# A change to a kernel

A Trainium2 kernel in Tile for eight cores. Each change is traced through the code before it is run; then its result is given, and at the end why.

## The inputs

From the reference program:

~~~python
D_MODEL = 1024
BATCH = 1
SEQ = 512
DEPTH = 2
MEM_LEN = 256
HEAD_DIM = 64
N_SB_HEADS = 8
N_FOX_HEADS = 8
N_MEM_HEADS = 4
MEM_HEAD_DIM = 128
SB_W = N_SB_HEADS * HEAD_DIM
FOX_W = N_FOX_HEADS * HEAD_DIM
MEM_W = N_MEM_HEADS * MEM_HEAD_DIM
N_BRANCH = 3
IN_W = 3 * SB_W + 3 * FOX_W + N_FOX_HEADS + MEM_W
D_FF = ((8 * D_MODEL // 3 + 127) // 128) * 128
Q_BLOCK = 128
RMS_EPS = 1e-6
kernel_name = 'hybrid_sb_fox_mem_macaron'
_drawn_inputs = setup_float32
def setup_float32(seed: int = 0) -> dict:
    key = jax.random.key(0)
    ks = jax.random.split(key, 32)
    L = DEPTH
    def w(k, shape, fan_in):
        return jax.random.normal(k, shape, jnp.float32) * (fan_in ** -0.5)
    def gain(k, shape):
        return 1.0 + 0.05 * jax.random.normal(k, shape, jnp.float32)
    return {
        'x': jax.random.normal(ks[0], (BATCH, SEQ, D_MODEL), jnp.float32),
        'mem': jax.random.normal(ks[1], (BATCH, MEM_LEN, D_MODEL), jnp.float32),
        'ffn1_pre_g': gain(ks[2], (L, D_MODEL)),
        'ffn1_post_g': gain(ks[3], (L, D_MODEL)),
        'ffn1_w_gate': w(ks[4], (L, D_MODEL, D_FF), D_MODEL),
        'ffn1_w_up': w(ks[5], (L, D_MODEL, D_FF), D_MODEL),
        'ffn1_w_down': w(ks[6], (L, D_FF, D_MODEL), D_FF),
        'mix_pre_g': gain(ks[7], (L, D_MODEL)),
        'mix_post_g': gain(ks[8], (L, D_MODEL)),
        'w_in': w(ks[9], (L, D_MODEL, IN_W), D_MODEL),
        'b_forget': 2.0 + 0.5 * jax.random.normal(ks[10], (L, N_FOX_HEADS), jnp.float32),
        'mem_norm_g': gain(ks[11], (D_MODEL,)),
        'w_mem_kv': w(ks[12], (L, D_MODEL, 2 * MEM_W), D_MODEL),
        'w_gate': w(ks[13], (L, D_MODEL, N_BRANCH * D_MODEL), D_MODEL),
        'b_gate': 0.02 * jax.random.normal(ks[14], (L, N_BRANCH * D_MODEL), jnp.float32),
        'w_br_sb': w(ks[15], (L, SB_W, D_MODEL), SB_W),
        'w_br_fox': w(ks[16], (L, FOX_W, D_MODEL), FOX_W),
        'w_br_mem': w(ks[17], (L, MEM_W, D_MODEL), MEM_W),
        'w_out': w(ks[18], (L, D_MODEL, D_MODEL), D_MODEL),
        'ffn2_pre_g': gain(ks[19], (L, D_MODEL)),
        'ffn2_post_g': gain(ks[20], (L, D_MODEL)),
        'ffn2_w_gate': w(ks[21], (L, D_MODEL, D_FF), D_MODEL),
        'ffn2_w_up': w(ks[22], (L, D_MODEL, D_FF), D_MODEL),
        'ffn2_w_down': w(ks[23], (L, D_FF, D_MODEL), D_FF),
    }
def setup_float32(seed=0):
    import zlib
    import numpy as np
    out = dict(_drawn_inputs(seed))
    spreads = {}
    factors = {'mem_norm_g': 5.854, 'b_gate': 7.169}
    for name, (base, spread) in spreads.items():
        noise = np.random.default_rng([zlib.crc32(name.encode()), seed]).standard_normal(out[name].shape)
        drawn = base * np.exp(spread * noise) if base else spread * noise
        out[name] = __import__('jax').numpy.asarray(drawn.astype(out[name].dtype))
    for name, factor in factors.items():
        out[name] = (out[name] * factor).astype(out[name].dtype)
    return out
def setup_inputs():
    return {k: jnp.asarray(v).astype(jnp.bfloat16) for k, v in setup_float32(0).items()}
~~~

## The kernel

This version passes the check below. Parts that the changes do not touch are left out, as marked.

~~~python
# ... lines 1 to 3 stand in the diff
from concourse import mybir
AF = mybir.ActivationFunctionType
ALU = mybir.AluOpType
AX = mybir.AxisListType
BF = mybir.dt.bfloat16
F32 = mybir.dt.float32
ET = mybir.EngineType
GROUPS = [list(range(8))]
CORES = ("core_a", "core_b", "hbm")
HID = 352
HT = (128, 128, 96)
# ... lines 15 to 20 stand in the diff
    return {
        "ffn1_w_gate": col, "ffn1_w_up": col, "ffn1_w_down": row,
        "ffn2_w_gate": col, "ffn2_w_up": col, "ffn2_w_down": row,
        "w_br_sb": col, "w_br_fox": col, "w_br_mem": col,
        "w_out": row,
    }
def _constants():
# ... lines 28 to 35 left out
    neg_one = -np.ones((128, 128), np.float32)
    spread = np.zeros((128, 128), np.float32)
    spread[:8] = (np.arange(8)[:, None] == (b // 16))
    packed = np.concatenate([ident, tri_incl, mask_fox, mask_sb, keep_sb, neg_tri, neg_one, spread], 1)
# ... lines 40 to 55 stand in the diff
        s.n, s.succ, s.done, s.path = len(self.steps), [], None, 0.0
        for d in s.deps:
# ... lines 58 to 122 stand in the diff
    packed, same = _constants()
    packed_d = nc.inline_tensor(packed, name="cpacked")
    same_d = nc.inline_tensor(same, name="csame")
    pid = nc.partition_id()
    plan = Planner(dict(ps=8, t512=8, F=4, uc=2, hid=4, G=4, oa=4, S=4, wt=4, PT=3, pn=3, pm=4))
    def PE(cols, fn, deps, **k):
        return plan.add("PE", cols * 0.00053 + 0.02, fn, deps, **k)
    def DV(dur, fn, deps, **k):
        return plan.add("DVE", dur, fn, deps, **k)
    def AC(dur, fn, deps, **k):
# ... lines 133 to 138 stand in the diff
        tc.sbuf_pool(name="act", bufs=4) as ap,
        tc.sbuf_pool(name="persist", bufs=1) as hp,
        tc.psum_pool(name="ps", bufs=8) as pp,
        tc.manual_schedule(engines={ET.PE, ET.DVE, ET.Activation, ET.Pool, ET.SP}),
    ):
        def ps(dt=F32):
            return pp.tile([128, 512 if dt == F32 else 1024], dt, name="ps", tag="ps")
        last_pe = [None]
        def mm(dst, lhsT, rhs, s, e):
            last_pe[0] = nc.tensor.matmul(dst, lhsT, rhs, start=s, stop=e)
        def transpose(dst, src):
            nc.tensor.transpose(dst, src, ident)
        nc.scalar.preload_act_table_set("natural_log_exp_and_others")
        XC = {0: ap.tile([128, 1024], BF, name="xc0", tag="t512", bufs=8)}
# ... lines 153 to 155 left out
        g0 = cp.tile([128, 1024], BF, name="g0")
        nc.scalar.dma_start(out=g0[:], in_=ins["ffn1_pre_g"][0:1, :].partition_broadcast(128).rearrange("p a b -> p (a b)"))
        G = cp.tile([128, 128], F32, name="G")
# ... lines 159 to 172 left out
        def small_loads():
            for q in range(8):
                nc.gpsimd.dma_start(
                    out=XR[q * 16:q * 16 + 16, :, :],
                    in_=ins["x"][0].rearrange("(c s i) d -> i c s d", c=NC, i=16)[:, :, bass.ds(pid, 1), q * 128:(q + 1) * 128]
                    .rearrange("i c s d -> i c (s d)"))
            for i, n in enumerate(gnames):
                nc.gpsimd.dma_start(out=graw[:, i, :, :], in_=ins[n].rearrange("l (q e) -> q l e", q=8))
            nc.gpsimd.dma_start(out=G[:], in_=same_d[:, :])
# ... lines 182 to 187 stand in the diff
            def fn():
                for dst, src in dmas():
                    d = nc.sync.dma_start(out=dst, in_=src)
                    if pace and last_pe[0] is not None:
                        tc.add_manual_dep(
                            d.ins, last_pe[0].ins.name,
                            mybir.DependencyInfo(mybir.DependencyClass.Sync, mybir.DependencyReason.DATA),
                            reason="pace the weight loads")
            s = plan.add("SP", max(0.6, dur * (2.0 if pace else 1.0)), fn, deps, lat=2.2, name=name, rank=rank)
# ... lines 197 to 204 stand in the diff
                t["u"] = wp.tile([128, 8 * HID + 32], BF, name=f"wu{l}{f}", tag="wu", bufs=2)
                t["d"] = wp.tile([128, 3, 1024], BF, name=f"wd{l}{f}", tag="wd", bufs=2)
                for x in "gu":
                    nc.gpsimd.memset(t[x][:, 8 * HID:], 0.0)
                W[l, f] = t
            a = PL(0.3, alloc, deps, lat=0.1)
# ... lines 211 to 226 stand in the diff
            t["qm"] = wqm = wp.tile([128, 8, 128], BF, name=f"wqm{l}")
            t["ga"] = wga = wp.tile([128, 8, 3, 128], BF, name=f"wga{l}")
            t["mk"] = wmk = wp.tile([128, 8, 192], BF, name=f"wmk{l}")
            t["br"] = wbr = wp.tile([128, 3, 4, 128], BF, name=f"wbr{l}")
            t["o"] = wo = wp.tile([128, 1024], BF, name=f"wo{l}")
            braw = wp.tile([128, 4], BF, name=f"braw{l}")
# ... lines 233 to 254 stand in the diff
                for rr in range(0, 8, 4):
                    r["br"].append(load(128 * 512, lambda b=b, n=n, rr=rr: [
                        (wbr[q * 16:(q + 1) * 16, b, :, :],
                         ins[n][l, q * 64:(q + 1) * 64, :].rearrange("(c p) f -> p c f", p=16)) for q in range(rr, rr + 4)], short=True))
            r["o"] = [load(128 * 2048, lambda: [(wo[:], ins["w_out"][l])])]
        memraw = wp.tile([128, 2, 1024], BF, name="memraw")
        mg = wp.tile([128, 1024], BF, name="mg")
        gains = cp.tile([128, 6, 2, 128], BF, name="gains")
        def gain(i):
            pt = ps()
            mm(pt[:, 0:256], spread[0:8, :], graw[:, i, :, :].rearrange("p l e -> p (l e)"), True, True)
            nc.vector.tensor_scalar(gains[:, i, :, :].rearrange("p l e -> p (l e)"), pt[:, 0:256],
                                    0.5 if i in (1, 5) else 1.0, None, op0=ALU.mult)
        H = [hp.tile([128, 128], F32, name=f"H{c}") for c in range(NC)]
        MH = [hp.tile([128, 1], F32, name=f"MH{c}") for c in range(NC)]
        U = [hp.tile([128, 8, 8, 16], BF, name=f"U{c}") for c in range(NC)]
# ... lines 271 to 277 stand in the diff
            cell = {}
            def ld():
                if c:
                    XC[c] = ap.tile([128, 1024], BF, name=f"xc{c}", tag="t512", bufs=8)
                    nc.sync.dma_start(out=XC[c][:], in_=ins["x"][0, c * 128:(c + 1) * 128, :])
            d = [plan.add("SP", 0.8, ld, (), lat=2.0, acq="t512", rank=(250.0, 150.0, 140.0)[c - 1]) if c else PL(0.01, ld, (), lat=3.4, acq="t512")]
            def sq():
                cell["j"] = ap.tile([128, 1024], BF, name="fj", tag="F")
                cell["st"] = ap.tile([128, 3], F32, name="st0", bufs=12)
                nc.scalar.activation(cell["j"][:], XC[c][:], AF.Square, accum_out=cell["st"][:, 0:1])
                act_ln(cell["st"][:, 1:2], cell["st"][:, 0:1], bias=eps[:], scale=1.0 / 1024)
                nc.scalar.activation(cell["st"][:, 2:3], cell["st"][:, 1:2], AF.Exp, scale=-0.5)
            s = AC(1.4, sq, d, acq="F", rel="F")
# ... lines 291 to 298 stand in the diff
                if h == 0:
                    cell["p"] = ps(BF)
                for k in range(4 * h, 4 * h + 4):
                    transpose(cell["p"][:, k * 128:(k + 1) * 128], cell["u"][:, k * 128:(k + 1) * 128])
# ... lines 303 to 316 stand in the diff
            h = PL(0.4, lambda: nc.gpsimd.tensor_copy(H[c][:], XR[:, c, :]), [small], rank=-20)
            def sq():
                cell["j"] = ap.tile([128, 128], F32, name="junk")
                cell["st"] = ap.tile([128, 1], F32, name="sti", bufs=12)
                nc.vector.scalar_tensor_tensor(cell["j"][:], XR[:, c, :], 1.0, XR[:, c, :], op0=ALU.mult, op1=ALU.mult, accum_out=cell["st"][:])
            s = DV(0.25, sq, [small], rank=-20)
            def g():
                cell["p"] = ps()
                mm(cell["p"][:, 0:1], G[:], cell["st"][:], True, True)
            m = PE(128, g, [s], acq=1, rank=-20)
            e = DV(0.1, lambda: nc.vector.tensor_copy(MH[c][:], cell["p"][:, 0:1]), [m], rel=1, rank=-20)
            return [h, e]
        holder = {}
        first_sems = [16]
        def exchange(c, F, deps, post, pre):
            cell = holder[c] = {}
            third = post[0] == 1
            def rs():
                with tc.collective(replica_groups=GROUPS, shared_outs=[FR[c][:], U[c][:]] + ([OA[c][:]] if third else []), shared_ins=[F()[:]], sems=first_sems.pop() if first_sems else 3 if third else 2, stream=f"s{c}") as cc:
                    cell["cc"] = cc
                    r = cc.sems[-1]
                    inc = cc.remote_dma_broadcast_einops(
                        FR[c][:], F()[:], remote_sem=r,
                        reduce="R (S i) (j e) -> S (j i) e", sizes=dict(i=16, j=8), op=ALU.add)
                    cc.wait_inc(r, inc, acquire=[FR[c][:]], acquire_for_writing=[F()[:]])
            s = PL(0.8, rs, deps, lat=4.3, rel="F")
# ... lines 343 to 356 stand in the diff
                n = 3
                def hw():
                    nc.vector.scalar_tensor_tensor(cell["j"][:], H[c][:], 2.0, cell["w"][:], op0=ALU.mult, op1=ALU.mult, accum_out=cell["st"][:, 1:2])
# ... lines 360 to 366 stand in the diff
            sg = PE(256, g, last, acq=1)
            def r1():
                cell["r"] = ap.tile([128, 4], F32, name="r", bufs=12)
                act_ln(cell["r"][:, 0:1], cell["p"][:, 0:1], bias=eps[:])
                nc.scalar.activation(cell["r"][:, 1:2], cell["r"][:, 0:1], AF.Exp, scale=-0.5)
            if pre is not None:
# ... lines 373 to 382 left out
                sh = DV(0.22, lambda: nc.vector.scalar_tensor_tensor(
                    H[c][:], cell["w"][:], cell["r"][:, 1:2], H[c][:], op0=ALU.mult, op1=ALU.add), [s1, sm])
                def r2():
                    act_ln(cell["r"][:, 2:3], MH[c][:], bias=eps[:])
                    nc.scalar.activation(cell["r"][:, 3:4], cell["r"][:, 2:3], AF.Exp, scale=-0.5)
# ... lines 388 to 403 stand in the diff
                        U[c][:].rearrange("p r k i -> p r (k i)"), cell["us"][:], remote_sem=cc.sems[-2], repeat="R p f -> S p R f")
                    cc.wait_inc(cc.sems[-2], inc, acquire=[U[c][:]], acquire_for_writing=[cell["us"][:]])
                return [PL(0.2, ag, [se], lat=2.7)]
            s1 = AC(0.4, r1, [sg], rel=1)
# ... lines 408 to 410 left out
            sh = DV(0.22, hb, [s1])
            full = U[c][:].rearrange("p r k i -> p (r k i)")
            def ag():
                cc = cell["cc"]
                inc = cc.remote_dma_broadcast_einops(
                    full.rearrange("p (j f) -> p j f", j=8), cell["hb"][:], remote_sem=cc.sems[-2],
                    repeat="R (j i) f -> S (R i) j f", sizes=dict(i=16))
                cc.wait_inc(cc.sems[-2], inc, acquire=[U[c][:]], acquire_for_writing=[cell["hb"][:]])
            sa = PL(0.2, ag, [sh], lat=2.6)
# ... lines 420 to 480 stand in the diff
                cell = {}
                def sq(t=t, cell=cell):
                    j = ap.tile([128, 1024], BF, name="fj", tag="F")
                    st = cell["st"] = ap.tile([128, 3], F32, name="st0", bufs=12)
# ... lines 485 to 491 stand in the diff
                    if t == 0:
                        mtc["mt"] = cp.tile([128, 8, 256], BF, name="mt", tag="gm")
                    cell["p"] = ps(BF)
                    for k in range(8):
                        transpose(cell["p"][:, k * 128:(k + 1) * 128], memraw[:, t, k * 128:(k + 1) * 128])
                p = PE(1024, tr, [s] + gdep + ev, acq=1)
                def e(h, t=t, cell=cell):
# ... lines 499 to 505 stand in the diff
                wmk = W[l]["mk"]
                cell = {}
                def kp(l=l, wmk=wmk, cell=cell):
                    cell["p"] = ps()
# ... lines 510 to 515 left out
                def e1(l=l, cell=cell):
                    nc.vector.tensor_copy(KM[l][:], cell["p"][:, 0:256])
                    nc.vector.tensor_copy(VM[l][:].rearrange("p t c -> p (t c)"), cell["p"][:, 256:384])
# ... lines 519 to 532 left out
        def mixer(c, l, udep, memdep):
            cell = {"nmm": 1}
            t = W[l]
            wl = WL[l]
            cols = slice(c * 128, c * 128 + 128)
            nk = (c + 1) * 128
# ... lines 539 to 544 left out
            def ev1():
                nc.vector.tensor_scalar(QS[l][:, cols], cell["pq"][0:64, 0:128], 0.125, None, op0=ALU.mult)
            def ev2():
                nc.scalar.copy(KS[l][:, cols], cell["pq"][0:64, 128:256])
                nc.scalar.mul(QF[l][0:64, cols], cell["pq"][64:128, 0:128], 0.125)
            def ev3():
# ... lines 551 to 557 stand in the diff
                cell["uc"] = ap.tile([128, 8, 8, 16], BF, name="uc", bufs=2)
                nc.vector.tensor_copy(cell["uc"][:], U[c][:].rearrange("p r k i -> p k r i"))
            s = DV(0.35, ucopy, udep, acq="uc")
            def pv():
                cell["pv"] = ps()
                for k in range(8):
                    mm(cell["pv"][:, 0:129], cell["uc"][:, k, :, :].rearrange("p r i -> p (r i)"), t["v"][:, k, 0:129], k == 0, k == 7)
            p = PE(1040, pv, [s] + wl["v"], acq=1, rel="uc")
            def f1():
                cell["fl"] = ap.tile([128, 4], F32, name="fl", bufs=12)
                nc.scalar.activation(cell["fl"][:, 0:1], cell["pv"][:, 128:129], AF.Exp, scale=-1.0, bias=t["nb"][:, 0:1])
            s = AC(0.2, f1, [p] + wl["nb"])
            def f2():
                a = cell["fl"]
                nc.vector.tensor_scalar(a[:, 0:1], a[:, 0:1], 1e18, None, op0=ALU.min)
                nc.vector.tensor_scalar(a[:, 1:2], cell["pv"][:, 128:129], -1.0, t["nb"][:, 0:1], op0=ALU.mult, op1=ALU.add)
            s2 = DV(0.2, f2, [s])
            sv = DV(0.2, lambda: nc.vector.tensor_copy(V[l][:, c, :], cell["pv"][:, 0:128]), [p, s2], rel=1)
# ... lines 576 to 603 left out
                cell["pm"] = ps()
# ... lines 605 to 607 left out
            def evm():
                cell["qm"] = ap.tile([128, 128], BF, name="qm", bufs=6)
# ... lines 610 to 630 left out
            def z2():
                z = cell["z2"] = ps()
                S = cell["S"]
# ... lines 634 to 644 left out
            def softmax(key, n, scale, p, tag):
                st = {}
                def m1():
                    st["t"] = ap.tile([128, 4], F32, name="smt", bufs=12)
# ... lines 649 to 651 left out
                def m2():
                    st["e"] = ap.tile([128, 512], F32, name="pe", tag="t512", bufs=8)
                    nc.scalar.activation(st["e"][:, 0:n], cell[key][:, 0:n], AF.Exp, bias=st["t"][:, 1:2], scale=scale, accum_out=st["t"][:, 2:3])
                s = AC(0.15 + n * 0.00085, m2, [s], rel=1, acq="t512")
                def m3():
                    nc.vector.reciprocal(st["t"][:, 3:4], st["t"][:, 2:3])
                    cell[key + "p"] = ap.tile([128, 512 if tag == "pn" else 256], BF, name=tag, bufs=3 if tag == "pn" else 4)
# ... lines 659 to 665 left out
            sfx = softmax("zf", nk, 1.0, p, "pn")
            def zm():
                cell["zm"] = ps()
                mm(cell["zm"][:, 0:256], cell["qm"][:], KM[l][:], True, True)
            p = PE(256, zm, [sqm] + memdep, acq=1)
# ... lines 671 to 686 stand in the diff
                    mm(po[0:64, 0:128], V[l][:, kb, 0:64], cell["wt"][:, kb * 128:(kb + 1) * 128], kb == 0, kb == c)
                for kb in range(c + 1):
                    mm(po[0:64, 128:256], V[l][:, kb, 64:128], cell["PT"][:, kb * 128:(kb + 1) * 128], kb == 0, kb == c)
                for kb in range(2):
                    mm(po[0:64, 256:384], VM[l][:, kb, :], cell["PT"][:, nk + kb * 128:nk + (kb + 1) * 128], kb == 0, kb == 1)
# ... lines 692 to 711 left out
            sg = []
# ... lines 713 to 742 left out
            ev = two_banks(c, cell, lambda h: [(cell["acc"][:], t["o"][:, h * 512:(h + 1) * 512])], [s] + wl["o"])
            return (lambda: cell["F"]), ev
        load_ffn(0, 1, pace=False)
        gdep = []
        gpe = {}
        for i in range(6):
            def gm(i=i):
                gpe[i] = ps()
                mm(gpe[i][:, 0:256], spread[0:8, :], graw[:, i, :, :].rearrange("p l e -> p (l e)"), True, True)
            p = PE(256, gm, [small], acq=1, rank=-20)
# ... lines 753 to 771 stand in the diff
            if l == 0:
# ... lines 773 to 783 stand in the diff
            if l == 0:
                load_ffn(1, 2, deps=done)
        total = plan.run()
        print("planned", total)
~~~

## The check

Each version is built for the chip and then run in the instruction-level simulator with its race detector on. The run must end, and the outputs must be finite and agree with the reference within bounds. A version can fail by a data race, a semaphore race, a deadlock, NaN or inf, wrong values, a read of memory that it has not written, or a refusal by the build. The simulator fills memory that was never written with NaN and refuses most reads of bytes that still belong to an earlier tile. Tile gives a tile its slot at its first write; tiles of one tag take their slots in the order in which the code first writes them, while other ready work may be reordered; a deadlock over slots is found when the kernel is built.

## Change 1, to the kernel above

~~~diff
--- before.py
+++ after.py
@@ -1,3 +1,5 @@
+import heapq
+import random
 import ml_dtypes
 import numpy as np
 import concourse.bass as bass
@@ -15,6 +17,7 @@
 NEG = -1.0e30
 NC = 4
 SKEW = 5.0
+TRIALS = 1
 def input_shard_spec():
     col = (None, None, CORES)
     row = (None, CORES, None)
@@ -40,16 +43,16 @@
     same = (a % 16 == b % 16).astype(np.float32) / 1024.0
     return packed.astype(ml_dtypes.bfloat16), same.astype(np.float32)
 class Step:
-    __slots__ = ("eng", "dur", "fn", "deps", "acq", "rel", "lat", "succ", "path", "n", "done", "name", "rank", "pri")
+    __slots__ = ("eng", "dur", "fn", "deps", "acq", "rel", "lat", "succ", "path", "n", "done", "name", "rank", "stage")
 class Planner:
     def __init__(self, limits):
         self.steps = []
         self.limits = dict(limits)
-        self.bonus = 0.0
+        self.stage = ("all", None)
     def add(self, eng, dur, fn, deps=(), acq=0, rel=0, lat=0.2, name="", rank=0.0):
         s = Step()
         s.eng, s.dur, s.fn, s.lat, s.name, s.rank = eng, dur, fn, lat, name, rank
-        s.pri = self.bonus
+        s.stage = self.stage
         s.acq = {"ps": acq} if isinstance(acq, int) and acq else dict.fromkeys(acq.split(), 1) if acq else {}
         s.rel = {"ps": rel} if isinstance(rel, int) and rel else dict.fromkeys(rel.split(), 1) if rel else {}
         s.deps = [d for d in deps if d is not None]
@@ -58,65 +61,100 @@
             d.succ.append(s)
         self.steps.append(s)
         return s
+    def simulate(self, pri):
+        order = []
+        left = [len(s.deps) for s in self.steps]
+        at = [0.0] * len(self.steps)
+        ready = {}
+        for s in self.steps:
+            if not s.deps:
+                ready.setdefault(s.eng, []).append(s)
+        free = {}
+        have = dict(self.limits)
+        events = [0.0]
+        t = 0.0
+        rels = []
+        end_all = 0.0
+        while len(order) < len(self.steps):
+            t = heapq.heappop(events)
+            while events and events[0] <= t + 1e-9:
+                t = heapq.heappop(events)
+            while rels and rels[0][0] <= t + 1e-9:
+                for k in heapq.heappop(rels)[2].items():
+                    have[k[0]] += k[1]
+            for eng in sorted(ready):
+                if eng == "NONE":
+                    for s in list(ready[eng]):
+                        if at[s.n] <= t + 1e-9:
+                            ready[eng].remove(s)
+                            order.append((t, s))
+                            for k, v in s.rel.items():
+                                have[k] += v
+                    continue
+                if free.get(eng, 0.0) > t + 1e-9:
+                    continue
+                best = None
+                for s in ready[eng]:
+                    if at[s.n] <= t + 1e-9 and (best is None or pri[s.n] > pri[best.n]):
+                        if all(have[k] >= v for k, v in s.acq.items()):
+                            best = s
+                if best is None:
+                    continue
+                s = best
+                ready[eng].remove(s)
+                order.append((t, s))
+                for k, v in s.acq.items():
+                    have[k] -= v
+                end = t + s.dur
+                free[eng] = end
+                heapq.heappush(events, end)
+                if s.rel:
+                    when = end + (s.lat if eng == "POOL" else 0.15)
+                    heapq.heappush(rels, (when, s.n, s.rel))
+                    heapq.heappush(events, when)
+                done = end + s.lat
+                end_all = max(end_all, done)
+                for x in s.succ:
+                    left[x.n] -= 1
+                    at[x.n] = max(at[x.n], done)
+                    if not left[x.n]:
+                        ready.setdefault(x.eng, []).append(x)
+                        heapq.heappush(events, at[x.n])
+            if not events:
+                return 1e9, order
+        return end_all, order
     def run(self):
         for s in reversed(self.steps):
             s.path = s.dur + s.lat + max((x.path for x in s.succ), default=0.0)
-        for s in self.steps:
-            s.pri += s.path + s.rank
-        left = {s.n: len(s.deps) for s in self.steps}
-        at = {}
-        waiting = {}
-        ready = {s.n: 0.0 for s in self.steps if not s.deps}
-        free = {}
-        rels = []
-        t, have = 0.0, dict(self.limits)
-        remaining = len(self.steps)
-        while remaining:
-            for when, n in [x for x in rels if x[0] <= t + 1e-9]:
-                for k, v in n.items():
-                    have[k] += v
-                rels.remove((when, n))
-            picked = True
-            while picked:
-                picked = False
-                by_eng = {}
-                for n, when in ready.items():
-                    s = self.steps[n]
-                    if when <= t + 1e-9 and free.get(s.eng, 0.0) <= t + 1e-9:
-                        if any(have[k] < v for k, v in s.acq.items()):
-                            continue
-                        b = by_eng.get(s.eng)
-                        if b is None or (s.pri, -s.n) > (b.pri, -b.n):
-                            by_eng[s.eng] = s
-                for s in sorted(by_eng.values(), key=lambda s: -s.pri):
-                    if any(have[k] < v for k, v in s.acq.items()):
-                        continue
-                    picked = True
-                    remaining -= 1
-                    del ready[s.n]
-                    for k, v in s.acq.items():
-                        have[k] -= v
-                    s.fn()
-                    end = t + s.dur
-                    free[s.eng] = end
-                    if s.rel:
-                        rels.append((end + (s.lat if s.eng == "POOL" else 0.15), s.rel))
-                    s.done = end + s.lat
-                    for x in s.succ:
-                        left[x.n] -= 1
-                        at[x.n] = max(at.get(x.n, 0.0), s.done)
-                        if not left[x.n]:
-                            ready[x.n] = at[x.n]
-            nxt = [w for w in ready.values() if w > t + 1e-9]
-            nxt += [w for w in free.values() if w > t + 1e-9]
-            nxt += [w for w, _ in rels if w > t + 1e-9]
-            if remaining:
-                t = min(nxt)
+        base = [s.path + s.rank for s in self.steps]
+        rng = random.Random(1)
+        stages = sorted({s.stage for s in self.steps})
+        best = None
+        cur = {}
+        for k in stages:
+            cur[k] = SKEW * (NC - 1 - k[1]) if k[1] is not None else 0.0
+        noise = [0.0] * len(self.steps)
+        for trial in range(TRIALS):
+            c, nz = dict(cur), noise
+            if trial:
+                if rng.random() < 0.5:
+                    for k in rng.sample(stages, 3):
+                        c[k] += rng.gauss(0, 4.0)
+                else:
+                    nz = list(noise)
+                    for _ in range(25):
+                        nz[rng.randrange(len(nz))] += rng.gauss(0, 6.0)
+            total, order = self.simulate([base[s.n] + c[s.stage] + nz[s.n] for s in self.steps])
+            if best is None or total <= best[0]:
+                best = (total, order)
+                cur, noise = c, nz
+        for t, s in best[1]:
+            s.fn()
         busy = {}
         for s in self.steps:
             busy[s.eng] = busy.get(s.eng, 0) + s.dur
         print("busy", busy, "path", max(s.path for s in self.steps))
-        return t
+        return best[0]
 def kernel(tc, ins, outs):
     nc = tc.nc
     out = outs[0]
@@ -133,6 +171,8 @@
         return plan.add("ACT", dur, fn, deps, **k)
     def PL(dur, fn, deps, **k):
         return plan.add("POOL", dur, fn, deps, **k)
+    def FREE(rel, deps):
+        plan.add("NONE", 0.0, lambda: None, deps, rel=rel, lat=0.0)
     with (
         tc.sbuf_pool(name="const", bufs=1) as cp,
         tc.sbuf_pool(name="wts", bufs=1) as wp,
@@ -182,6 +222,10 @@
             nc.gpsimd.dma_start(out=cst[:, 128:], in_=packed_d[:, 128:])
         small = PL(8.0, small_loads, (), lat=2.0, rank=-50)
         W, WL = {}, {}
+        def rows(w):
+            return w.rearrange("(a m x) c -> a x m c", a=4, x=32)
+        def quarters(tile, src):
+            return [(tile[32 * h:32 * h + 32], src[h]) for h in range(4)]
         last_load = [None]
         def load(nbytes, dmas, deps=(), pace=True, short=False, name="", rank=0.0):
             dur = nbytes / 330e3 * (2 if short else 1)
@@ -197,8 +241,8 @@
             return s
         def load_ffn(l, f, deps=(), pace=True):
             t = {}
-            gs = ins[f"ffn{f}_w_gate"][l].rearrange("(k p) c -> p k c", p=128)
-            us = ins[f"ffn{f}_w_up"][l].rearrange("(k p) c -> p k c", p=128)
+            gs = rows(ins[f"ffn{f}_w_gate"][l])
+            us = rows(ins[f"ffn{f}_w_up"][l])
             ds_ = ins[f"ffn{f}_w_down"][l]
             def alloc():
                 t["g"] = wp.tile([128, 8 * HID + 32], BF, name=f"wg{l}{f}", tag="wg", bufs=2)
@@ -211,16 +255,15 @@
             res = {}
             for x, src in (("g", gs), ("u", us)):
                 res[x] = []
-                n = 2 if pace else 4
-                for h in range(0, 8, n):
-                    res[x].append(load(128 * n * HID * 2, lambda x=x, src=src, h=h: [
-                        (t[x][:, h * HID:(h + n) * HID].rearrange("p (k c) -> p k c", k=n), src[:, h:h + n, :])],
+                for h in range(4):
+                    res[x].append(load(32 * 8 * HID * 2, lambda x=x, src=src, h=h: [
+                        (t[x][32 * h:32 * h + 32, 0:8 * HID].rearrange("p (k c) -> p k c", k=8), src[h])],
                         deps=[a], pace=pace, rank=0.0 if pace else 300.0 if x == "g" else 200.0))
             res["d"] = [load(HT[m] * 2048, lambda m=m: [(t["d"][0:HT[m], m, :], ds_[m * 128:m * 128 + HT[m], :])], deps=[a], pace=pace)
                         for m in range(3)]
             WL[l, f] = res
         def load_mix(l):
-            win = ins["w_in"][l].rearrange("(k p) c -> p k c", p=128)
+            win = rows(ins["w_in"][l])
             t = W[l] = {}
             t["qk"] = wqk = wp.tile([128, 8, 4, 64], BF, name=f"wqk{l}")
             t["v"] = wv = wp.tile([128, 8, 130], BF, name=f"wv{l}")
@@ -233,22 +276,23 @@
             t["nb"] = nb = wp.tile([128, 4], F32, name=f"nb{l}")
             B = 128 * 2 * 8
             r = WL[l] = {}
-            r["qk"] = [load(B * 64, lambda i=i, off=off: [(wqk[:, :, i, :], win[:, :, bass.ds(pid * 64 + off, 64)])], short=True)
+            r["qk"] = [load(B * 64, lambda i=i, off=off: quarters(wqk[:, :, i, :], win[:, :, :, bass.ds(pid * 64 + off, 64)]), short=True)
                        for i, off in enumerate((0, 1536, 512, 2048))]
-            r["v"] = [load(B * 64, lambda: [(wv[:, :, 0:64], win[:, :, bass.ds(pid * 64 + 1024, 64)])], short=True),
-                      load(B * 64, lambda: [(wv[:, :, 64:128], win[:, :, bass.ds(pid * 64 + 2560, 64)])], short=True),
-                      load(B * 32, lambda: [(wv[:, :, 128:129], win[:, :, bass.ds(pid + 3072, 1)])])]
+            r["v"] = [load(B * 64, lambda: quarters(wv[:, :, 0:64], win[:, :, :, bass.ds(pid * 64 + 1024, 64)]), short=True),
+                      load(B * 64, lambda: quarters(wv[:, :, 64:128], win[:, :, :, bass.ds(pid * 64 + 2560, 64)]), short=True),
+                      load(B * 32, lambda: quarters(wv[:, :, 128:129], win[:, :, :, bass.ds(pid + 3072, 1)]))]
             bb = [load(2000, lambda b=b: [(braw[:, 1 + b:2 + b], ins["b_gate"][l, bass.ds(pid * 128 + b * 1024, 128)].unsqueeze(1))])
                   for b in range(3)]
             bb.append(load(2000, lambda: [(braw[:, 0:1], ins["b_forget"][l:l + 1, bass.ds(pid, 1)].partition_broadcast(128).rearrange("p a b -> p (a b)"))]))
             r["nb"] = [PL(0.2, lambda: nc.gpsimd.tensor_scalar(nb[:], braw[:], -1.0, None, op0=ALU.mult), bb)]
-            r["qm"] = [load(B * 128, lambda: [(wqm[:], win[:, :, bass.ds((pid // 2) * 128 + 3080, 128)])], short=True)]
-            gs = ins["w_gate"][l].rearrange("(k p) c -> p k c", p=128)
-            r["ga"] = [load(B * 128, lambda b=b: [(wga[:, :, b, :], gs[:, :, bass.ds(pid * 128 + b * 1024, 128)])], short=True)
-                       for b in range(3)]
+            r["qm"] = [load(B * 64, lambda h=h: quarters(wqm[:], win[:, :, :, bass.ds((pid // 2) * 128 + 3080, 128)])[2 * h:2 * h + 2], short=True)
+                       for h in range(2)]
+            gs = rows(ins["w_gate"][l])
+            r["ga"] = [load(B * 64, lambda b=b, h=h: quarters(wga[:, :, b, :], gs[:, :, :, bass.ds(pid * 128 + b * 1024, 128)])[2 * h:2 * h + 2], short=True)
+                       for b in range(3) for h in range(2)]
             r["ga"].append(r["nb"][0])
             ms = ins["w_mem_kv"][l].rearrange("(k p) c -> p k c", p=128)
-            r["mk"] = [load(B * 128, lambda: [(wmk[:, :, 0:128], ms[:, :, bass.ds((pid // 2) * 128, 128)])], short=True),
+            r["mk"] = [*[load(B * 64, lambda h=h: [(wmk[:, 4 * h:4 * h + 4, 0:128], ms[:, 4 * h:4 * h + 4, bass.ds((pid // 2) * 128, 128)])], short=True) for h in range(2)],
                        load(B * 64, lambda: [(wmk[:, :, 128:192], ms[:, :, bass.ds(pid * 64 + 512, 64)])], short=True)]
             r["br"] = []
             for b, n in enumerate(("w_br_sb", "w_br_fox", "w_br_mem")):
@@ -271,7 +315,7 @@
         FR = [hp.tile([128, 128], BF, name=f"FR{c}") for c in range(NC)]
         OA = [hp.tile([128, 4, 3, 128], BF, name=f"OA{c}") for c in range(NC)]
         def uk(c, k):
-            return U[c][:, :, k, :]
+            return U[c][:, :, (k % 4) * 2 + k // 4, :]
         def act_ln(dst, src, **k):
             nc.scalar.activation(dst, src, AF.Ln, **k)
         def first_norm(c):
@@ -291,8 +335,12 @@
             def sc(h):
                 if h == 0:
                     cell["u"] = ap.tile([128, 1024], BF, name="u0", tag="uc", bufs=2)
-                q = slice(h * 512, h * 512 + 512)
-                nc.vector.scalar_tensor_tensor(cell["u"][:, q], XC[c][:, q], cell["st"][:, 2:3], g0[:, q], op0=ALU.mult, op1=ALU.mult)
+                q = slice(4 * h, 4 * h + 4)
+                def am(x):
+                    return x.rearrange("p (a m x) -> p a m x", a=4, x=32)[:, :, q, :]
+                nc.vector.scalar_tensor_tensor(
+                    cell["u"][:].rearrange("p (m a x) -> p a m x", m=8, x=32)[:, :, q, :], am(XC[c][:]),
+                    cell["st"][:, 2:3], am(g0[:]), op0=ALU.mult, op1=ALU.mult)
             a = DV(0.65, lambda: sc(0), [s], acq="uc")
             b = DV(0.65, lambda: sc(1), [s, a], rel="t512")
             def tr(h):
@@ -303,14 +351,15 @@
             ta = PE(512, lambda: tr(0), [a], acq=1)
             tb = PE(512, lambda: tr(1), [b, ta], rel="uc")
             def ev(h):
-                dst = U[c][:].rearrange("p r k i -> p k r i")[:, 4 * h:4 * h + 4]
+                dst = U[c][:].rearrange("p r (b f) i -> p f b r i", f=2)[:, h]
                 src = cell["p"][:, h * 512:(h + 1) * 512].rearrange("p (k r i) -> p k r i", k=4, r=8)
                 if h:
                     nc.vector.tensor_copy(dst, src)
                 else:
                     nc.scalar.copy(dst, src)
             ea = AC(0.5, lambda: ev(0), [ta, tb])
-            eb = DV(0.6, lambda: ev(1), [tb, ea], rel=1)
+            eb = DV(0.4, lambda: ev(1), [tb])
+            FREE("ps", [ea, eb])
             return [ea, eb]
         def shard_init(c):
             cell = {}
@@ -343,14 +392,14 @@
             f = FR[c]
             def w():
                 cell["w"] = ap.tile([128, 128], F32, name="w")
-                cell["st"] = ap.tile([128, 3], F32, name="st", bufs=12)
                 cell["j"] = ap.tile([128, 128], F32, name="junk")
                 nc.vector.tensor_tensor(cell["w"][:], f[:], gains[:, post[0], post[1], :], op=ALU.mult)
             sw = DV(0.2, w, [s] + gdep)
             def f2():
+                cell["st"] = ap.tile([128, 3], F32, name="st", bufs=12)
                 j = ap.tile([128, 128], F32, name="junka")
                 nc.scalar.activation(j[:], f[:], AF.Square, accum_out=cell["st"][:, 0:1])
-            sf2 = AC(0.3, f2, [s, sw] if False else [s, sw])
+            sf2 = AC(0.3, f2, [s])
             last = [sf2]
             n = 1
             if pre is not None:
@@ -360,7 +409,7 @@
                 def w2():
                     j = ap.tile([128, 128], F32, name="junka")
                     nc.scalar.activation(j[:], cell["w"][:], AF.Square, accum_out=cell["st"][:, 2:3])
-                last += [DV(0.22, hw, [sw]), AC(0.3, w2, [sw])]
+                last += [DV(0.22, hw, [sw, sf2]), AC(0.3, w2, [sw, sf2])]
             def g():
                 cell["p"] = ps()
                 mm(cell["p"][:, 0:n], G[:], cell["st"][:, 0:n], True, True)
@@ -388,16 +437,10 @@
                 s2 = AC(0.4, r2, [sm])
                 def us():
                     cell["u"] = ap.tile([128, 128], BF, name="u", bufs=6)
+                    cell["us"] = ap.tile([128, 128], BF, name="us", bufs=6)
                     nc.vector.scalar_tensor_tensor(cell["u"][:], H[c][:], cell["r"][:, 3:4], gains[:, pre[0], pre[1], :], op0=ALU.mult, op1=ALU.mult)
-                su = DV(0.22, us, [sh, s2])
-                def tr():
-                    cell["pt"] = ps(BF)
-                    transpose(cell["pt"][:, 0:128], cell["u"][:])
-                st = PE(128, tr, [su], acq=1)
-                def ev():
-                    cell["us"] = ap.tile([128, 128], BF, name="us", bufs=6)
-                    nc.vector.tensor_copy(cell["us"][:], cell["pt"][:, 0:128])
-                se = DV(0.2, ev, [st], rel=1)
+                    nc.vector.transpose(cell["us"][:], cell["u"][:])
+                se = DV(0.45, us, [sh, s2])
                 def ag():
                     cc = cell["cc"]
                     inc = cc.remote_dma_broadcast_einops(
@@ -420,61 +463,67 @@
             return [plan.add("SP", 0.6, lambda: nc.sync.dma_start(out=out[0, c * 128:(c + 1) * 128, :], in_=full), [sa], lat=2.0)]
         def two_banks(c, cell, lhs_rhs, deps, key="F"):
             ev = []
+            last_m = None
             for h in range(2):
                 def m(h=h):
+                    if not h:
+                        cell["F"] = ap.tile([128, 1024], BF, name="F")
                     cell[f"pf{h}"] = pt = ps()
                     todo = lhs_rhs(h)
                     for i, (a, b) in enumerate(todo):
                         mm(pt[:], a, b, i == 0, i == len(todo) - 1)
-                p = PE(512 * cell["nmm"], m, deps, acq=1, rel="hid" if cell["nmm"] == 3 and h else "")
+                p = last_m = PE(512 * cell["nmm"], m, deps + [last_m], acq="ps" if h else "ps F", rel="hid" if cell["nmm"] == 3 and h else "")
                 def e(h=h):
-                    if "F" not in cell:
-                        cell["F"] = ap.tile([128, 1024], BF, name="F")
                     d = cell["F"][:, h * 512:(h + 1) * 512]
                     if h:
                         nc.scalar.copy(d, cell[f"pf{h}"][:])
                     else:
                         nc.vector.tensor_copy(d, cell[f"pf{h}"][:])
-                ev.append((AC if h else DV)(0.5 if h else 0.6, e, [p] + ev, rel=1, acq="" if h else "F"))
+                ev.append((AC if h else DV)(0.5 if h else 0.6, e, [p], rel=1))
             return ev
         def ffn(c, l, f, udep):
             cell = {"nmm": 3}
             wl = WL[l, f]
-            def proj(kind, m):
-                if m == 0:
-                    cell[kind] = ps()
+            def proj(kind, m, bank, col):
+                if col == 0:
+                    cell[bank] = ps()
                 w = W[l, f][kind]
                 for k in range(8):
-                    mm(cell[kind][:, m * 128:(m + 1) * 128], w[:, k * HID + m * 128:k * HID + (m + 1) * 128], uk(c, k), k == 0, k == 7)
+                    mm(cell[bank][:, col:col + 128], w[:, k * HID + m * 128:k * HID + (m + 1) * 128], uk(c, k), k == 0, k == 7)
             sg = []
-            for kind in "gu":
-                for m in range(3):
-                    sg.append(PE(1024, lambda kind=kind, m=m: proj(kind, m), udep + wl[kind] + sg[-1:], acq=1 if m == 0 else 0))
-            def e1():
-                cell["e"] = ap.tile([128, 384], F32, name="e", tag="t512", bufs=8)
-                nc.scalar.activation(cell["e"][:], cell["g"][:, 0:384], AF.Exp, scale=-1.0)
-            s = AC(0.4, e1, [sg[2]], acq="t512")
-            s = DV(0.25, lambda: nc.vector.tensor_scalar(cell["e"][:], cell["e"][:], 1e18, None, op0=ALU.min), [s])
-            def e2():
-                act_ln(cell["e"][:], cell["e"][:], bias=1.0)
-                nc.scalar.activation(cell["e"][:], cell["e"][:], AF.Exp, scale=-1.0)
-            s = AC(0.8, e2, [s])
-            def e3():
-                nc.vector.tensor_tensor(cell["e"][:], cell["e"][:], cell["g"][:, 0:384], op=ALU.mult)
-            s = DV(0.45, e3, [s], rel=1)
-            def e4():
-                cell["h"] = ap.tile([128, 384], BF, name="hid")
-                nc.vector.tensor_tensor(cell["h"][:], cell["e"][:], cell["u"][:, 0:384], op=ALU.mult)
-            s = DV(0.45, e4, [s, sg[5]], rel="ps t512", acq="hid")
+            for kind, m, bank, col in (("g", 0, "A", 0), ("g", 1, "A", 128), ("g", 2, "B", 0), ("u", 2, "B", 128), ("u", 0, "C", 0), ("u", 1, "C", 128)):
+                sg.append(PE(1024, lambda kind=kind, m=m, bank=bank, col=col: proj(kind, m, bank, col),
+                             udep + wl[kind] + sg[-1:], acq="" if col else "ps hid" if bank == "A" else "ps"))
+            def silu(bank, n, dep, up, updep, m0):
+                def e1():
+                    if bank == "A":
+                        cell["h"] = ap.tile([128, 384], BF, name="hid")
+                    cell["e" + bank] = ap.tile([128, 512], F32, name="e", tag="t512", bufs=8)
+                    nc.scalar.activation(cell["e" + bank][:, 0:n], cell[bank][:, 0:n], AF.Exp, scale=-1.0)
+                s = AC(0.06 + n * 0.00085, e1, [dep], acq="t512")
+                s = DV(0.06 + n * 0.00055, lambda: nc.vector.tensor_scalar(cell["e" + bank][:, 0:n], cell["e" + bank][:, 0:n], 1e18, None, op0=ALU.min), [s])
+                def e2():
+                    e = cell["e" + bank][:, 0:n]
+                    act_ln(e, e, bias=1.0)
+                    nc.scalar.activation(e, e, AF.Exp, scale=-1.0)
+                s = AC(0.12 + n * 0.0017, e2, [s])
+                def e3():
+                    e = cell["e" + bank][:, 0:n]
+                    nc.vector.tensor_tensor(e, e, cell[bank][:, 0:n], op=ALU.mult)
+                s = DV(0.06 + n * 0.00105, e3, [s], rel="ps" if bank == "A" else "")
+                def e4():
+                    nc.vector.tensor_tensor(cell["h"][:, m0:m0 + n], cell["e" + bank][:, 0:n], cell[up][:, 256 - n if bank == "B" else 0:256], op=ALU.mult)
+                return DV(0.06 + n * 0.00105, e4, [s, updep], rel="ps t512")
+            hs = [silu("A", 256, sg[1], "C", sg[5], 0), silu("B", 128, sg[3], "B", sg[3], 256)]
             ev = two_banks(c, cell, lambda h: [(cell["h"][0:HT[m], m * 128:(m + 1) * 128],
                                                 W[l, f]["d"][0:HT[m], m, h * 512:(h + 1) * 512]) for m in range(3)],
-                           [s] + wl["d"])
+                           hs + wl["d"])
             return (lambda: cell["F"]), ev
         KM = [wp.tile([128, 256], BF, name=f"km{l}") for l in range(2)]
         VM = [wp.tile([128, 2, 64], BF, name=f"vm{l}") for l in range(2)]
         mtc = {}
         def mem_setup():
-            d1 = load(128 * 4096, lambda: [(memraw[:], ins["mem"][0].rearrange("(t p) d -> p t d", p=128))])
+            d1 = [load(128 * 2048, lambda t=t: [(memraw[:, t, :], ins["mem"][0, t * 128:(t + 1) * 128, :])]) for t in range(2)]
             d2 = load(128 * 2048, lambda: [(mg[:], ins["mem_norm_g"][:].unsqueeze(0).partition_broadcast(128).rearrange("p a b -> p (a b)"))])
             ev = []
             for t in range(2):
@@ -485,7 +534,7 @@
                     nc.scalar.activation(j[:], memraw[:, t, :], AF.Square, accum_out=st[:, 0:1])
                     act_ln(st[:, 1:2], st[:, 0:1], bias=eps[:], scale=1.0 / 1024)
                     nc.scalar.activation(st[:, 2:3], st[:, 1:2], AF.Exp, scale=-0.5)
-                s = AC(1.4, sq, [d1], acq="F", rel="F")
+                s = AC(1.4, sq, [d1[t]], acq="F", rel="F")
                 s = DV(1.2, lambda t=t, cell=cell: nc.vector.scalar_tensor_tensor(
                     memraw[:, t, :], memraw[:, t, :], cell["st"][:, 2:3], mg[:], op0=ALU.mult, op1=ALU.mult), [s, d2])
                 def tr(t=t, cell=cell):
@@ -499,7 +548,8 @@
                     (nc.scalar.copy if h else nc.vector.tensor_copy)(
                         mtc["mt"][:, 4 * h:4 * h + 4, t * 128:(t + 1) * 128], cell["p"][:, h * 512:(h + 1) * 512].rearrange("p (k c) -> p k c", k=4))
                 a = DV(0.6, lambda e=e: e(0), [p])
-                b = AC(0.5, lambda e=e: e(1), [p, a], rel=1)
+                b = AC(0.5, lambda e=e: e(1), [p])
+                FREE("ps", [a, b])
                 ev += [a, b]
             res = []
             for l in range(2):
@@ -551,7 +601,8 @@
                 nc.vector.tensor_copy(KF[l][0:64, cols], cell["pq"][64:128, 128:256])
             a1 = DV(0.2, ev1, [p])
             a2 = AC(0.4, ev2, [p])
-            a3 = DV(0.2, ev3, [p, a1, a2], rel=1)
+            a3 = DV(0.2, ev3, [p])
+            FREE("ps", [a1, a2, a3])
             sbk = [a1, a2, prev.get(("ks", l))]
             prev["ks", l] = a2
             def ucopy():
@@ -671,16 +722,17 @@
             smm = softmax("zm", 256, 128.0 ** -0.5, p, "pm")
             def tr():
                 cell["pt"] = ps(BF)
+                cell["PT"] = ap.tile([128, 768], BF, name="PT", bufs=3)
                 for kb in range(c + 1):
                     transpose(cell["pt"][:, kb * 128:(kb + 1) * 128], cell["zfp"][:, kb * 128:(kb + 1) * 128])
                 for kb in range(2):
                     transpose(cell["pt"][:, nk + kb * 128:nk + (kb + 1) * 128], cell["zmp"][:, kb * 128:(kb + 1) * 128])
-            p = PE(nk + 256, tr, [sfx, smm], acq=1, rel="pn pm")
+            p = PE(nk + 256, tr, [sfx, smm], acq="ps PT", rel="pn pm")
             def evt():
-                cell["PT"] = ap.tile([128, 768], BF, name="PT", bufs=3)
                 nc.vector.tensor_copy(cell["PT"][:, 0:nk], cell["pt"][:, 0:nk])
-            e1 = DV(0.06 + nk * 0.00105, evt, [p], acq="PT")
-            e2 = AC(0.3, lambda: nc.scalar.copy(cell["PT"][:, nk:nk + 256], cell["pt"][:, nk:nk + 256]), [p, e1], rel=1)
+            e1 = DV(0.06 + nk * 0.00105, evt, [p])
+            e2 = AC(0.3, lambda: nc.scalar.copy(cell["PT"][:, nk:nk + 256], cell["pt"][:, nk:nk + 256]), [p])
+            FREE("ps", [e1, e2])
             def av1():
                 cell["po"] = po = ps()
                 for kb in range(c + 1):
@@ -753,19 +805,19 @@
             gdep.append(DV(0.35, lambda i=i: nc.vector.tensor_scalar(
                 gains[:, i, :, :].rearrange("p l e -> p (l e)"), gpe[i][:, 0:256],
                 0.5 if i in (1, 5) else 1.0, None, op0=ALU.mult), [p], rel=1, rank=-20))
-        def each():
+        def each(name):
             for c in range(NC):
-                plan.bonus = SKEW * (NC - 1 - c)
+                plan.stage = (name, c)
                 yield c
-            plan.bonus = 0.0
-        ud = [first_norm(c) for c in each()]
-        hd = [shard_init(c) for c in each()]
+            plan.stage = ("all", None)
+        ud = [first_norm(c) for c in each("n")]
+        hd = [shard_init(c) for c in each("i")]
         load_mix(0)
         load_ffn(0, 2)
         md = None
         for l in range(2):
             done = []
-            for c in each():
+            for c in each(f"f1{l}"):
                 F, ev = ffn(c, l, 1, ud[c])
                 done += ev
                 ud[c] = exchange(c, F, ev + (hd[c] if l == 0 else []), (1, l), (2, l))
@@ -773,11 +825,11 @@
                 load_ffn(1, 1, deps=done)
                 load_mix(1)
                 md = mem_setup()
-            for c in each():
+            for c in each(f"m{l}"):
                 F, ev = mixer(c, l, ud[c], md[l])
                 ud[c] = exchange(c, F, ev, (3, l), (4, l))
             done = []
-            for c in each():
+            for c in each(f"f2{l}"):
                 F, ev = ffn(c, l, 2, ud[c])
                 done += ev
                 ud[c] = exchange(c, F, ev, (5, l), (0, l + 1) if l == 0 else None)
~~~

### Trace

1. The diff, in order.
 - Imports and `TRIALS = 1`; `Step` has `stage` for `pri`.
 - `Planner.run` becomes `simulate` plus a replay of the order; new `FREE` steps on engine "NONE".
 - New `rows` and `quarters`. The tiles `wg`, `wu`, `wqk`, `wv`, `wqm` and `wga` are loaded with another feature order; `wd`, `wbr` and `wo` keep theirs.
 - `load_mix` splits `qm`, `ga` and `mk` loads.
 - `uk` reads slot `(k % 4) * 2 + k // 4` of `U`.
 - `first_norm`: permuted `sc` and `ev`, `FREE` for its bank.
 - `exchange`: `st` moves into `f2`; the PE transpose of `u` becomes `nc.vector.transpose`, with one PSUM bank less.
 - `two_banks`: `F` is taken on the PE step. `ffn`: banks A, B, C and `silu`.
 - `mem_setup`, mixer `a1..a3` and `PT`: looser order, `FREE`. Stages replace the bonus.

2. Planner. With one trial, `total <= best[0]` is not needed, since `best is None` stores the order. Priority is path + rank + skew, as before. Does a blocked step lose its wake-up? Each pick pushes its `end`, each release its `when`, each newly ready step its `at`. A `FREE` step adds to `have` when its event is popped, and the sorted engines put "NONE" before "PE", the only engine that acquires `ps`. That closes. `sorted` over stages compares ("all", None) only with different first strings, so None is never compared with an integer.

3. Weights. `"(a m x) c -> a x m c"` with a=4, x=32 gives m=8. `quarters` writes `src[h]` to partitions 32h..32h+31. So partition 32a+x, chunk k of a weight tile holds feature 256a + 32k + x. First trip h=0, k=0, x=0: feature 0. Middle h=2, k=3, x=5: 512+96+5 = 613. Last h=3, k=7, x=31: 768+224+31 = 1023. All 1024 rows are covered and all four quarters are loaded; in `load_mix`, the `[2 * h:2 * h + 2]` slices give quarters 0,1 then 2,3.

4. Does the DVE transpose deliver that order? The reduce puts row j*16+i, column e, with feature 128j+e, on each core. The Trainium skill's VectorE page states that the DVE transposes 32×32 blocks independently. So `us[32A+x, 32B+y] = u[32A+y, 32B+x]`, where j = 2A + y//16 and i = y%16, feature 256A + 128(y//16) + 32B + x. That is chunk m = 4(y//16)+B. Its column 32B+y lies in slot 2B + y//16 of `U`. `uk` for k=m gives (m%4)*2 + m//4 = 2B + y//16. k=0 reads slot 0, k=1 slot 2, k=4 slot 1, k=7 slot 7. The FFN matmuls through `uk` therefore match their weights. Input and output are bf16 SBUF tiles with dims divisible by 32.

5. Does `first_norm` store the same slots? `sc` writes `u[128m+32a+x]` from `XC[256a+32m+x]`, with m in 4h..4h+3. After the PE transpose of chunk k, partition 32a+x holds feature 256a+32k+x. `ev(h)` views slots as `(b f)`, f=2, takes f=h, and writes chunk 4h+b to slot 2b+h. For h=1, b=0: chunk 4 goes to slot 1. That agrees with `uk`. The access has three free dims, and both halves together write every byte of `u`, each half before its half of `tr` reads it.

6. Who reads `U` by another route than `uk`? The mixer does: `nc.vector.tensor_copy(cell["uc"][:], U[c][:].rearrange("p r k i -> p k r i"))`. It appears without change; the hunk at 551 ends at the line `def ucopy():`. So `uc[:, s]` is slot s of `U`, in slot order. By step 4, slot s holds chunk m = 4(s%2) + s//2.

7. The consumer is `mm(cell["pv"][:, 0:129], cell["uc"][:, k, :, :]..., t["v"][:, k, 0:129], k == 0, k == 7)`, also unchanged. `t["v"]` is `wv`, loaded by `quarters(wv[:, :, 0:64], win[:, :, :, ...])`, so its index k is chunk k. First trip k=0: slot 0 is chunk 0, a match. k=1: `uc` slot 1 is chunk 4, features 256a+128+x, against weight rows 256a+32+x. k=3: chunk 5 against 3. k=4: chunk 2 against 4. k=7: chunk 7 against 7. Six of eight chunks multiply activations by weight rows of other features.

8. Does another line undo it? The old mapping had `uk(c, k)` on slot k, so the old copy was in chunk order; the new `uk` carries a permutation that the copy lacks. No printed line permutes `uc` or `wv` again. Columns 0:128 become `V[l]` of both self-attention branches, and column 128 the forget logit. All of them are finite but mixed, about as large as the right ones, in both layers, for all four chunks.

9. `ffn` banks. A holds g0,g1 (256 columns), B g2 and u2, C u0,u1. `silu("A")` releases A after its `e3`, C after its `e4`; `silu("B")` reads `B[:, 128:256]` and releases B after `e4`. Three acquires meet three releases. `h` columns 0:256 and 256:384 are both written before the down projection, which depends on `hs`. The last weight read ends at 7*352+384 = 2848, the tile's width, whose tail the memset fills.

10. Slots. `F` is taken on PE and released in `rs`; `hid` is taken with bank A and released at the second down matmul. The counts are taken earlier than the first writes, so a slot is not overbooked. B and C can finish without a further `hid` or `F`, which leaves no printed cycle.

11. `exchange`: `st` is created in `f2`, and `hw` and `w2` now wait on `sf2`, so the name exists. The ACT and DVE reads of one bank that lost their plan dependency are kept apart by Tile's same-bank tracking, so no PSUM conflict follows. `mk` keeps `(k p)` rows and `mt` keeps plain chunks, which agree.

12. Weighing: the build, the slots and the races show no fault in printed lines. The mismatch of slot-ordered `uc` with chunk-ordered `wv` is certain on every schedule. The run is expected to end with finite outputs that differ from the reference beyond the bounds, as the value path of two of three branches is scrambled.

Verdict before the run: it gives wrong values (chance of passing: 4 in 100).

### Result

The version was refused by the build.

~~~text
AssertionError: scalar_tensor_tensor: out lowers to [[1024, 128], [32, 4], [128, 4], [1, 32]], which has 3 free dimensions of more than one element; the compiler back end takes at most two besides the partition dimension (contiguous dimensions merge: slice or rearrange the operand so that they do, or issue one scalar_tensor_tensor per outer index) (the compiler back end: "ScalarTensorTensor instruction requires 2D or 3D inputs")
~~~

## Trying a fix

The message refuses the output of `scalar_tensor_tensor` in `sc`. The view `"p (m a x) -> p a m x"` cut by `q` gives a=4 at step 32, m=4 at step 128 and x=32 at step 1, behind the partition entry `[1024, 128]`. No neighbours merge, so three free dimensions remain where two are allowed; the change's permuted view set this off. One instruction per `a` keeps the required order and leaves m and x. Steps 6 to 8 hold a second fault behind it: `pv` pairs slot k of `uc` with chunk k of `wv`. Chunk k lies in slot `(k % 4) * 2 + k // 4`, as in `uk`. Indexing `uc` so in `pv` cures it and leaves the copy's access pattern alone.

~~~diff
--- before.py
+++ after.py
@@ -339,7 +339,8 @@
                 def am(x):
                     return x.rearrange("p (a m x) -> p a m x", a=4, x=32)[:, :, q, :]
-                nc.vector.scalar_tensor_tensor(
-                    cell["u"][:].rearrange("p (m a x) -> p a m x", m=8, x=32)[:, :, q, :], am(XC[c][:]),
-                    cell["st"][:, 2:3], am(g0[:]), op0=ALU.mult, op1=ALU.mult)
+                for a in range(4):
+                    nc.vector.scalar_tensor_tensor(
+                        cell["u"][:].rearrange("p (m a x) -> p a m x", m=8, x=32)[:, a, q, :], am(XC[c][:])[:, a, :, :],
+                        cell["st"][:, 2:3], am(g0[:])[:, a, :, :], op0=ALU.mult, op1=ALU.mult)
             a = DV(0.65, lambda: sc(0), [s], acq="uc")
             b = DV(0.65, lambda: sc(1), [s, a], rel="t512")
@@ -613,5 +614,5 @@
                 cell["pv"] = ps()
                 for k in range(8):
-                    mm(cell["pv"][:, 0:129], cell["uc"][:, k, :, :].rearrange("p r i -> p (r i)"), t["v"][:, k, 0:129], k == 0, k == 7)
+                    mm(cell["pv"][:, 0:129], cell["uc"][:, (k % 4) * 2 + k // 4, :, :].rearrange("p r i -> p (r i)"), t["v"][:, k, 0:129], k == 0, k == 7)
             p = PE(1040, pv, [s] + wl["v"], acq=1, rel="uc")
             def f1():
~~~

Each instruction now writes 4 by 32 elements at steps 128 and 1, and its inputs merge to 128 contiguous ones, so the refusal should go. The four instructions of each half still cover all its bytes, and no tile or bank is added. The value projection then pairs equal chunks. The risk is in left-out consumers of `wqk`, `wqm` and `wga`, which likely go through `uk`, and in a schedule fault that the early refusal hid. A pass is more likely than not. Chance of passing: 73 in 100.

The patched version passed the check.

The pass confirms that the build accepts `sc` with one instruction per `a`; the patched version was not run on a chip. The patch cures the refusal, adds no plan dependency, and gives up only the single instruction per half. The `pv` index rests on the trace's arithmetic, since no run tested it alone; permuting in `ucopy` was another place to mend. That the left-out consumers go through `uk` was a guess at left-out lines.

## Why change 1 failed

The rule that decides the case comes from the message: `scalar_tensor_tensor` takes at most two free dimensions of more than one element besides the partition dimension, counted after contiguous ones merge. The earlier `sc` used the plain slice `cell["u"][:, q]`, one free dimension.

The second fault, which the refusal hid, has its own rule: both operands of an accumulating matmul must hold the same features at each k. The old `uk` read slot k, so slot order was chunk order and the copy to `uc` agreed with `wv`.

On a chip. The build refuses this version, so no program exists and nothing reaches a chip.

The trace in hindsight. Step 5 went wrong. It says "The access has three free dims" and passes on without asking whether `scalar_tensor_tensor` accepts three; the operand's legality was never checked. The count was right, and the diff gives what it needs. What the diff does not show is the limit of two, which the message supplies; the printed `tensor_copy` calls on four-dimensional views do not settle it. Step 12's finding that the build shows no fault rested on that omission, and so its expectation that the run ends with finite, wrong outputs was false: the build refused the version and nothing ran.

Steps 6 to 8 name a second fault, `uc` in slot order against `wv` in chunk order. The arithmetic holds, and the patched version changes that index to `(k % 4) * 2 + k // 4`, so it does not have the fault. It could not be met first, since the build refuses earlier; wrong values from it are likely but not run.

To carry over. When a rearranged view becomes an operand of `scalar_tensor_tensor`, write out its steps and counts, merge what is contiguous, and count the free dimensions of more than one element that are left: the builder takes at most two. Do this before tracing values, because a refusal comes before any value fault.
